# A change to a kernel

A Trainium2 kernel in Tile for eight cores. Each change is traced through the code before it is run; then its result is given, and at the end why.

## The inputs

From the reference program:

~~~python
D_MODEL = 1024
BATCH = 1
SEQ = 512
DEPTH = 1
GRID_W = 64
CTX_LEN = 256
D_CONV = 1024
CONV_WIDTH = 31
N_HEADS = 8
QK_NOPE = 128
QK_ROPE = 64
V_DIM = 128
Q_LORA = 384
KV_LORA = 256
ROPE_THETA = 10000.0
Q_BLOCK = 128
ATTN_SCALE = (QK_NOPE + QK_ROPE) ** -0.5
D_FF = ((8 * D_MODEL // 3 + 255) // 256) * 256
EPS = 1e-6
_OFF_Q = 2 * D_CONV
_OFF_KV = _OFF_Q + Q_LORA
_OFF_KR = _OFF_KV + KV_LORA
_OFF_GATE = _OFF_KR + QK_ROPE
D_IN = _OFF_GATE + 2 * D_MODEL
kernel_name = "hybrid_conformer_mla_dit_block"
_first_inputs = setup_float32
_narrow_inputs = setup_float32
~~~

The reference program's inputs, by name, type and shape, before any split over the cores:

~~~text
x: bfloat16 [1, 512, 1024]
c: bfloat16 [1, 1024]
ctx: bfloat16 [1, 256, 1024]
c_ctx: bfloat16 [1024]
w_mod: bfloat16 [1, 1024, 6144]
b_mod: bfloat16 [1, 6144]
g_mix: bfloat16 [1, 1024]
g_ffn: bfloat16 [1, 1024]
w_in: bfloat16 [1, 1024, 4800]
g_q: bfloat16 [1, 384]
g_kv: bfloat16 [1, 256]
w_uq: bfloat16 [1, 384, 1536]
w_ukv: bfloat16 [1, 256, 2048]
w_o_mla: bfloat16 [1, 1024, 1024]
w_dw: bfloat16 [1, 31, 1024]
b_dw: bfloat16 [1, 1024]
ln_g: bfloat16 [1, 1024]
ln_b: bfloat16 [1, 1024]
w_pw: bfloat16 [1, 1024, 1024]
w_out: bfloat16 [1, 1024, 1024]
w_13: bfloat16 [1, 1024, 5632]
w_2: bfloat16 [1, 2816, 1024]
g_final: bfloat16 [1024]
~~~

## The kernel

This version passes the check below.

~~~python
import numpy as np
import concourse.bass as bass
import concourse.tile as tile
from concourse import mybir
BF = mybir.dt.bfloat16
H = mybir.dt.float16
F32 = mybir.dt.float32
AF = mybir.ActivationFunctionType
OP = mybir.AluOpType
AX = mybir.AxisListType
G = [list(range(8))]
P = 128
EPS = 1e-6
SCALE = 192.0 ** -0.5
ALL = ("core_a", "core_b", "hbm")
def input_shard_spec():
    return {
        "x": (None, ("core_a", "core_b"), None), "ctx": (None, ("core_a", "core_b"), None),
        "b_dw": (None, ALL),
        "w_dw": (None, None, ALL), "w_uq": (None, None, ALL), "w_ukv": (None, None, ALL),
    }
def _tables():
    tok = np.arange(512)
    inv = 10000.0 ** (-np.arange(0, 32, 2, dtype=np.float64) / 32.0)
    ang = np.zeros((64, 512))
    sgn = np.zeros((64, 1))
    for i in range(64):
        pos = tok // 64 if i < 32 else tok % 64
        ang[i] = pos * inv[i % 16]
        sgn[i] = -1.0 if (i % 32) < 16 else 1.0
    cs = np.concatenate([np.cos(ang), np.sin(ang) * sgn], axis=0)
    perm = np.zeros((128, 128))
    for i in range(64):
        perm[i, i] = 1.0
        perm[i ^ 16, 64 + i] = 1.0
    dup = np.zeros((128, 128))
    for i in range(64):
        for a in (0, 64):
            for b in (0, 64):
                dup[a + i, b + i] = 1.0
    big = np.concatenate([np.eye(128), perm, dup, cs], axis=1).astype(np.float16)
    flags = np.zeros((8, 128, 4), np.float32)
    for r in range(8):
        m = 1.0 - r % 2
        flags[r, :, 0] = m
        flags[r, :, 1] = 1.0 - m
        flags[r, :, 2] = 1.0 / 384 if r % 2 == 0 else 1.0 / 256
    return big, flags.reshape(1024, 4)
def kernel(tc: tile.TileContext, ins: dict, outs: list) -> None:
    nc = tc.nc
    v, act, pe, gp, sp = nc.vector, nc.scalar, nc.tensor, nc.gpsimd, nc.sync
    from contextlib import ExitStack
    es = ExitStack()
    es.enter_context(nc.allow_non_contiguous_dma("strided weight slices"))
    es.enter_context(nc.allow_low_precision("16-bit activations"))
    big_np, flag_np = _tables()
    cdram = nc.inline_tensor(big_np, name="ctab")
    fdram = nc.inline_tensor(flag_np, name="ftab")
    pool = es.enter_context(tc.sbuf_pool(name="sb", bufs=1))
    share = {"wm01": "B", "h2E0": "B", "wag": "C", "h2E2": "C", "hxE": "A", "yE": "A",
             "wl": "E", "x1E": "E", "yn": "f0", "x2": "f0", "ye": "f1", "h2": "f1",
             "latEx": "L", "wm24": "L", "w2": "w2", "hE0": "kp", "hE1": "krr", "hE2": "kn", "hh0": "vv", "hh1": "xn", "hh2": "cn", "m1": "sg",
             "ot": "w_out", "accP": "m2", "accPb": "uc2", "tmp0": "f0", "tmp1": "f1", "tmp2": "xn", "tmp3": "cn", "riE": "ct", "h2E1": "xt", "h2s": "w_o_mla", "yE": "w_pw", "x1b": "diag"}
    def T(shape, dt, name):
        return pool.tile(shape, dt, name=name, tag=share.get(name, name))
    def xchg(dst, src, stream, pat="R p f -> S p R f", a2a=False):
        with tc.collective(replica_groups=G, shared_outs=[dst], sems=1, stream=stream) as cc:
            (recv,) = cc.sems
            kw = {"rearrange" if a2a else "repeat": pat}
            inc = cc.remote_dma_broadcast_einops(dst, src, remote_sem=recv, **kw)
            cc.wait_inc(recv, inc, acquire=[dst])
    class Group:
        def __init__(self, outs, stream):
            self.cm = tc.collective(replica_groups=G, shared_outs=outs, sems=len(outs), stream=stream)
            self.cc = self.cm.__enter__()
            self.sems = list(self.cc.sems)
        def send(self, dst, src, pat="R p f -> S p R f", a2a=False):
            kw = {"rearrange" if a2a else "repeat": pat}
            sem = self.sems.pop(0)
            inc = self.cc.remote_dma_broadcast_einops(dst, src, remote_sem=sem, **kw)
            self.cc.wait_inc(sem, inc, acquire=[dst])
        def close(self):
            self.cm.__exit__(None, None, None)
    A2A = "R p S f -> S p R f"
    row = lambda ap: ap.flatten().rearrange("(a b) -> a b", b=P)
    ms = tc.manual_schedule(engines={mybir.EngineType.PE, mybir.EngineType.Activation, mybir.EngineType.DVE, mybir.EngineType.SP, mybir.EngineType.Pool})
    es.enter_context(ms)
    I32 = mybir.dt.int32
    epst = T([P, 1], F32, "epst")
    c2 = T([P, 2, 8], BF, "c2")
    xt = T([P, 1024], BF, "xt")
    ct = T([64, 1024], BF, "ct")
    ctab = T([P, 896], H, "ctab")
    vecA = T([61, P], BF, "vecA")
    vecC = T([64, P], BF, "vecC")
    fl = T([P, 4], F32, "fl")
    ident, perm, dup, csq = ctab[:, 0:P], ctab[0:64, P:2 * P], ctab[:, 2 * P:3 * P], ctab[:, 384:896]
    sp.dma_start(out=xt[:], in_=ins["x"][0])
    act.dma_start(out=c2[:, 0, :], in_=ins["c"][0].rearrange("(p k) -> p k", p=P))
    act.dma_start(out=c2[:, 1, :], in_=ins["c_ctx"][:].rearrange("(p k) -> p k", p=P))
    act.dma_start(out=ct[:], in_=ins["ctx"][0])
    act.preload_act_table_set("natural_log_exp_and_others")
    pid = sp.partition_id()
    c_id = pid % 2
    wmv = ins["w_mod"][0].rearrange("(p k) c -> p k c", p=P)
    winv = ins["w_in"][0].rearrange("(k p) c -> p k c", p=P)
    wm01 = T([P, 8, 256], BF, "wm01")
    sp.dma_start(out=wm01[:], in_=wmv[:, :, bass.ds(pid * 256, 256)])
    sp.dma_start(out=vecA[0:48, :], in_=row(ins["b_mod"][:, :]))
    sp.dma_start(out=vecA[48:56, :], in_=row(ins["g_mix"][:, :]))
    sp.dma_start(out=vecA[56:59, :], in_=row(ins["g_q"][:, :]))
    sp.dma_start(out=vecA[59:61, :], in_=row(ins["g_kv"][:, :]))
    sp.dma_start(out=fl[:], in_=fdram[bass.ds(pid * P, P), :])
    wl = T([P, 8, 384], BF, "wl")
    for k in (0, 2):
        sp.dma_start(out=wl[:, k:k + 2], in_=winv[:, k:k + 2, bass.ds(2048 + c_id * 384, 384)])
    v.memset(epst[:], EPS)
    ones = T([P, P], BF, "ones")
    v.memset(ones[:], 1.0)
    ss = T([P, 2], F32, "ss")
    rs = T([P, 2], F32, "rs")
    v.memset(ss[:], 1.0)
    gt = T([P, 3], F32, "gt")
    v.memset(gt[:], 1.0)
    up = T([P, 542], BF, "up")
    gp.memset(up[:], 0.0)
    kp = T([P, 768], H, "kp")
    gp.memset(kp[64:128, 512:768], 0.0)
    pidv = v.partition_id()
    tv = pidv // 2
    cv = pidv % 2
    def rsqrt(dst, src, scale):
        act.activation(dst, src, AF.Ln, scale=scale, bias=epst[:])
        act.activation(dst, dst, AF.Exp, scale=-0.5)
    wz = T([P, 512], BF, "wz")
    v.memset(wz[:], 0.0)
    def warm(n, tag):
        w = pp.tile([P, 512], F32, name="wrm", tag=tag, bufs=1)
        for _ in range(n):
            pe.matmul(w[:], wz[:, 0:P], wz[:], start=True, stop=True)
    psA = tc.psum_pool(name="psA", bufs=1)
    pp = psA.__enter__()
    small = lambda shape, dt, name: pp.tile(shape, dt, name=name, tag="small", bufs=1)
    xn = T([P, 1024], H, "xn")
    cn = T([64, 1024], H, "cn")
    ce = T([P, 16], F32, "ce")
    c2f = c2[:].rearrange("p j k -> p (j k)")
    v.tensor_scalar(ce[:], c2f, -80.0, None, OP.max)
    act.activation(ce[:], ce[:], AF.Exp, scale=-1.0)
    act.dma_start(out=ctab[:], in_=cdram[:, :])
    v.scalar_tensor_tensor(xn[:], xt[:], 1.0, xt[:], OP.mult, OP.mult, accum_out=ss[:, 0:1])
    act.activation(rs[:, 0:1], ss[:, 0:1], AF.Ln, scale=1.0 / 1024, bias=epst[:])
    act.activation(rs[:, 0:1], rs[:, 0:1], AF.Exp, scale=-0.5)
    v.tensor_scalar(ce[:], ce[:], 1.0, None, OP.add)
    v.reciprocal(ce[:], ce[:])
    sc = T([P, 8, 2], BF, "sc")
    v.tensor_tensor(sc[:].rearrange("p k j -> p j k"), ce[:].rearrange("p (j k) -> p j k", j=2), c2[:], OP.mult)
    act.activation(cn[:], ct[:], AF.Square, accum_out=ss[0:64, 1:2])
    act.activation(rs[:, 1:2], ss[:, 1:2], AF.Ln, scale=1.0 / 1024, bias=epst[:])
    act.activation(rs[:, 1:2], rs[:, 1:2], AF.Exp, scale=-0.5)
    v.tensor_scalar(xn[:], xt[:], rs[:, 0:1], None, OP.mult)
    v.tensor_copy(wl[0:1, 4, 0:1], xn[0:1, 0:1])
    sp.dma_start(out=wl[:, 4:8], in_=winv[:, 4:8, bass.ds(2048 + c_id * 384, 384)])
    wag = T([P, 2, 8, P], BF, "wag")
    for i in (1, 0):
        sp.dma_start(out=wag[:, i], in_=winv[:, :, bass.ds(i * 1024 + pid * P, P)])
    warm(4, "lp0")
    mp = small([P, 4], F32, "mp")
    for h in range(2):
        for k in range(8):
            pe.matmul(mp[:, 2 * h:2 * h + 2], wm01[:, k, h * P:(h + 1) * P], sc[:, k, :], start=(k == 0), stop=(k == 7))
    md = T([P, 4], F32, "md")
    v.tensor_copy(md[:], mp[:])
    mdE = T([P, 8, 4], F32, "mdE")
    xchg(mdE[:], md[:], "m")
    v.tensor_scalar(cn[:], ct[:], rs[0:64, 1:2], None, OP.mult)
    sp.dma_start(out=vecC[0:31, :], in_=ins["w_dw"][0])
    sp.dma_start(out=vecC[31:32, :], in_=ins["b_dw"][:, :])
    for i, n in enumerate(["g_ffn", "ln_g", "ln_b"]):
        act.dma_start(out=vecC[32 + 8 * i:40 + 8 * i, :], in_=row(ins[n][:, :]))
    act.dma_start(out=vecC[56:64, :], in_=row(ins["g_final"][:]))
    idb = T([P, P], BF, "idb")
    v.tensor_copy(idb[:], ident)
    xTp = [pp.tile([P, 4, P], H, name=f"xTp{i}") for i in range(2)]
    cTp = [pp.tile([P, 5 - 2 * i, 64], H, name=f"cTp{i}") for i in range(2)]
    for k in range(8):
        pe.transpose(xTp[k // 4][:, k % 4, :], xn[:, k * P:(k + 1) * P], ident)
    vpA = small([P, 61], BF, "vpA")
    pe.transpose(vpA[:], vecA[:], idb[0:61, 0:61])
    vA = T([P, 61], F32, "vA")
    v.tensor_copy(vA[:], vpA[:])
    warm(2, "lp1")
    for k in range(8):
        pe.transpose(cTp[k // 5][:, k % 5, :], cn[:, k * P:(k + 1) * P], ctab[0:64, 0:64])
    warm(2, "lp2")
    b1 = T([P, 8], F32, "b1")
    v.tensor_scalar(b1[:], vA[:, 8:16], 1.0, None, OP.add)
    mdv = mdE[:].rearrange("p r (h j) -> p (r h) j", h=2)
    bc2 = lambda ap: ap.unsqueeze(2).broadcast_to([P, 8, 2])
    tA = T([P, 8, 2], F32, "tA")
    tB = T([P, 8, 2], F32, "tB")
    v.tensor_tensor(tA[:], mdv[:, 8:16, :], bc2(b1[:]), OP.add)
    v.tensor_tensor(tB[:], mdv[:, 0:8, :], bc2(vA[:, 0:8]), OP.add)
    v.tensor_tensor(tA[:], tA[:], bc2(vA[:, 48:56]), OP.mult)
    wuq = T([P, 3, 192], BF, "wuq")
    wukv = T([P, 2, 256], BF, "wukv")
    hx = T([P, 8, 192], H, "hx")
    hxo = T([P, 512], H, "hxo")
    hxE = T([P, 8, 512], H, "hxE")
    wg = T([P, 8, 256], BF, "wg")
    mod_v = lambda out, src, k, j: v.tensor_scalar(out, src, tA[:, k, j:j + 1], tB[:, k, j:j + 1], OP.mult, OP.add)
    mod_a = lambda out, src, k, j: act.activation(out, src, AF.Identity, scale=tA[:, k, j:j + 1], bias=tB[:, k, j:j + 1])
    gr = Group([hxE[:, :, 0:256], hxE[:, :, 256:512]], "h")
    def own_half(i):
        v.tensor_copy(hxo[:, 256 * i:256 * i + 256].rearrange("p (k f) -> p k f", k=4), hx[:, 4 * i:4 * i + 4, bass.ds(cv * 64, 64)])
        gr.send(hxE[:, :, 256 * i:256 * i + 256], hxo[:, 256 * i:256 * i + 256])
    for k in range(4):
        mod_v(hx[:, k, 0:128], xTp[0][:, k, :], k, 0)
        mod_a(hx[:, 4 + k, 0:128], xTp[1][:, k, :], 4 + k, 0)
    own_half(0)
    for k in range(5):
        mod_v(hx[:, k, 128:192], cTp[0][:, k, :], k, 1)
        if k < 3:
            mod_a(hx[:, 5 + k, 128:192], cTp[1][:, k, :], 5 + k, 1)
        if k == 1:
            own_half(1)
    gr.close()
    for w in (wuq[0:1, 0, 0:1], wukv[0:1, 0, 0:1], wg[0:1, 0, 0:1]):
        v.tensor_copy(w, hxo[0:1, 511:512])
    sp.dma_start(out=wukv[:], in_=ins["w_ukv"][0].rearrange("(k p) c -> p k c", p=P))
    sp.dma_start(out=wuq[:], in_=ins["w_uq"][0].rearrange("(k p) c -> p k c", p=P))
    sp.dma_start(out=wg[:, 0:4], in_=winv[:, 0:4, bass.ds(2752 + pid * 256, 256)])
    gs = T([P, 3], F32, "gs")
    v.tensor_copy(gt[:, 0:2], vA[:, 59:61])
    v.tensor_scalar(gt[:], gt[:], fl[:, 1:2], None, OP.mult)
    v.scalar_tensor_tensor(gs[:], vA[:, 56:59], fl[:, 0:1], gt[:], OP.mult, OP.add)
    hxv = hxE[:].rearrange("p r (k f) -> p k r f", k=8)
    lps = [pp.tile([P, 192], F32, name=f"lp{j}", tag=f"lp{j}") for j in range(3)]
    for k in (0, 1, 5, 2, 6, 3, 4, 7):
        for j in range(3):
            pe.matmul(lps[j][:], wl[:, k, j * P:(j + 1) * P], hx[:, k, :], start=(k == 0), stop=(k == 7))
    xrp = pp.tile([P, 8, P], BF, name="xrp", tag="cTp1")
    for k in range(8):
        pe.transpose(xrp[:, k, :], xt[:, k * P:(k + 1) * P], idb[:])
    lsq = T([P, 3, 192], BF, "lsq")
    act.activation(lsq[:, 0, :], lps[0][:], AF.Square)
    act.activation(lsq[:, 1, :], lps[1][:], AF.Square)
    act.activation(lsq[:, 2, :], lps[2][:], AF.Square, scale=fl[:, 0:1])
    lsp = small([P, 192], F32, "lsp")
    for j in range(3):
        pe.matmul(lsp[:], ones[:], lsq[:, j, :], start=(j == 0), stop=(j == 2))
    lr = T([P, 192], F32, "lr")
    lrh = T([P, 192], H, "lrh")
    lr2 = T([P, 192], H, "lr2")
    act.activation(lr[:], lsp[:], AF.Ln, scale=fl[:, 2:3], bias=epst[:])
    act.activation(lrh[:], lr[:], AF.Exp, scale=-0.5)
    lg = T([P, 3, 192], H, "lg")
    for j in range(3):
        v.tensor_scalar(lg[:, j, :], lps[j][:], gs[:, j:j + 1], None, OP.mult)
    latx = T([P, 3, 128], H, "latx")
    latc = T([P, 3, 64], H, "latc")
    latEx = T([P, 8, 384], H, "latEx")
    latEc = T([P, 8, 192], H, "latEc")
    v.tensor_scalar(lr2[:], lrh[:], fl[:, 0:1], fl[:, 1:2], OP.mult, OP.add)
    gr = Group([latEx[:], latEc[:]], "l")
    for dst, e, c0, c1 in ((latx, latEx, 0, 128), (latc, latEc, 128, 192)):
        v.tensor_tensor(dst[:, 0:2, :], lg[:, 0:2, c0:c1], lrh[:, c0:c1].unsqueeze(1).broadcast_to([P, 2, c1 - c0]), OP.mult)
        v.tensor_tensor(dst[:, 2, :], lg[:, 2, c0:c1], lr2[:, c0:c1], OP.mult)
        gr.send(e[:], dst[:].rearrange("p j f -> p (j f)"))
    gr.close()
    us = T([P, 8, 128], BF, "us")
    attE = T([P, 8, 64], BF, "attE")
    gE = T([P, 8, 128], H, "gE")
    md2E = T([P, 32], F32, "md2E")
    gr = Group([us[:, :, 0:64], md2E[:].rearrange("p (r f) -> p r f", r=8), attE[:], gE[:]], "c")
    lvx = latEx[:].rearrange("p (t g) (j f) -> p g j t f", g=2, j=3)
    lvc = latEc[:].rearrange("p (t g) (j f) -> p g j t f", g=2, j=3)
    act.preload_act_table_set("exp_and_others")
    wsq = {n: T([P, 8, 1024], BF, n) for n in ("w_o_mla", "w_pw", "w_out")}
    wm24 = T([P, 8, 512], BF, "wm24")
    w13 = T([P, 8, 2, 384], BF, "w13")
    w2 = T([P, 22, 512], BF, "w2")
    f0 = nc.s_assert_within(pid * 384 - ((pid + 1) // 8) * 256, 0, 2432)
    pieces = {"wg": (wg[0:1, 4, 0:1], wg[:, 4:8], winv[:, 4:8, bass.ds(2752 + pid * 256, 256)]),
              "m24a": (wm24[0:1, 0, 0:1], wm24[:, 0:4], wmv[:, 0:4, bass.ds(2048 + pid * 512, 512)]),
              "m24b": (wm24[0:1, 4, 0:1], wm24[:, 4:8], wmv[:, 4:8, bass.ds(2048 + pid * 512, 512)])}
    for a_, n in (("o", "w_o_mla"), ("p", "w_pw"), ("t", "w_out")):
        wv = ins[n][0].rearrange("(k p) c -> p k c", p=P)
        for i in range(4):
            pieces[f"{a_}{i}"] = (wsq[n][0:1, 2 * i, 0:1], wsq[n][:, 2 * i:2 * i + 2, :], wv[:, 2 * i:2 * i + 2, :])
    w13v = ins["w_13"][0].rearrange("(k p) (h c) -> p k h c", p=P, h=2)
    for i, (k0, k1) in enumerate(((0, 4), (4, 6), (6, 8))):
        for h in range(2):
            pieces[f"f{2 * i + h}"] = (w13[0:1, k0, h, 0:1], w13[:, k0:k1, h, :], w13v[:, k0:k1, h, bass.ds(f0, 384)])
    w2v = ins["w_2"][0].rearrange("(t p) c -> p t c", p=P)
    for m in range(3):
        for i, ts in enumerate((slice(m, m + 10, 3), slice(m + 12, m + 19, 3))):
            for h in range(2):
                pieces[f"d{4 * m + 2 * i + h}"] = (w2[0:1, ts.start, h * 256:h * 256 + 1], w2[:, ts, h * 256:h * 256 + 256],
                                                  w2v[:, ts, bass.ds(c_id * 256 + h * 512, 256)])
    for h in range(2):
        pieces[f"d{12 + h}"] = (w2[0:1, 21, h * 256:h * 256 + 1], w2[:, 21, h * 256:h * 256 + 256], w2v[:, 21, bass.ds(c_id * 256 + h * 512, 256)])
    g, dst, sr = pieces.pop("o1")
    for k in range(2):
        pieces[f"o1{'ab'[k]}"] = (wsq["w_o_mla"][0:1, 2 + k, 0:1], dst[:, k], sr[:, k])
    def load(src, names, gates=9):
        for i, n in enumerate(names.split()):
            g, dst, sr = pieces.pop(n)
            if i < gates:
                v.tensor_copy(g, src)
            sp.dma_start(out=dst, in_=sr)
    load(latc[0:1, 0, 0:1], "wg p0")
    xres = T([P, 8, 64], BF, "xres")
    v.tensor_copy(xres[:], xrp[:, :, bass.ds(cv * 64, 64)])
    gps = pp.tile([P, 512], F32, name="gps", tag="xTp0")
    aps = pp.tile([P, 512], F32, name="aps", tag="xTp1")
    sg = T([P, 512], F32, "sg")
    sgt = T([P, 8, 2, 64], H, "sgt")
    for w, p in ((wag[:, 1], gps), (wag[:, 0], aps)):
        for k in range(8):
            pe.matmul(p[:], w[:, k, :], hxv[:, k], start=(k == 0), stop=(k == 7))
        if p is gps:
            vpC = small([P, 64], BF, "vpC")
            pe.transpose(vpC[:], vecC[:], idb[0:64, 0:64])
            act.activation(sg[:], gps[:], AF.Tanh, scale=0.5)
    vC = T([P, 64], F32, "vC")
    v.tensor_copy(vC[:], vpC[:])
    hw = T([P, 31], F32, "hw")
    v.tensor_scalar(hw[:], vC[:, 0:31], 0.5, None, OP.mult)
    lnh = T([P, 16], F32, "lnh")
    v.tensor_scalar(lnh[:], vC[:, 40:56], 0.5, None, OP.mult)
    wur = T([P, 3, 128], BF, "wur")
    v.tensor_copy(wur[:, :, 0:64], wuq[:, :, 128:192])
    for s in range(2):
        for h in range(2):
            d0, s0 = 64 + s * 32 + h * 16, 128 + s * 32 + (1 - h) * 16
            v.tensor_copy(wur[:, :, d0:d0 + 16], wuq[:, :, s0:s0 + 16])
    diag = T([P, 31, P], BF, "diag")
    TA, TD = range(20, 27), range(27, 31)
    for j in range(20):
        if j % 3 == 2:
            act.activation(diag[:, j, :], idb[:], AF.Copy, scale=hw[:, j:j + 1])
        else:
            (gp if j % 3 == 0 and j < 12 else v).tensor_scalar(diag[:, j, :], idb[:], hw[:, j:j + 1], None, OP.mult)
    v.scalar_tensor_tensor(up[:, 15:527], sg[:], 1.0, aps[:], OP.add, OP.mult)
    psA.__exit__(None, None, None)
    psB = tc.psum_pool(name="psB", bufs=1, reuse_waits="tile")
    pp = psB.__enter__()
    PS = lambda: pp.tile([P, 512], F32, name="ps", tag="ps", bufs=2)
    PSS = lambda: pp.tile([P, 1024], F32, name="S", tag="S", bufs=2)
    accP = T([P, 512], F32, "accP")
    accPb = T([P, 512], BF, "accPb")
    tmps = [T([P, 512], F32, f"tmp{i}") for i in range(4)]
    def prod(i):
        j = TA[i]
        act.activation((accP if i == 0 else tmps[i % 4])[:], up[:, j:j + 512], AF.Copy, scale=hw[:, j:j + 1])
        if i:
            gp.tensor_tensor((accPb if i == 6 else accP)[:], accP[:], tmps[i % 4][:], OP.add)
    for i in range(3):
        prod(i)
    cps = []
    def conv(j0, j1):
        for j in range(j0, j1):
            pe.matmul(cps[0][:], diag[:, j, :], up[:, j:j + 512], start=(j == 0), stop=False)
    qn = T([P, 512], H, "qn")
    qr = T([P, 512], H, "qr")
    kn = T([P, 768], H, "kn")
    krr = T([P, 768], H, "krr")
    vv = T([P, 6, P], H, "vv")
    ckv = T([P, 2, 256], H, "ckv")
    p0 = PS()
    pe.matmul(p0[:], perm, lvx[0:64, 1, 2, :, :], start=True, stop=True)
    v.tensor_tensor(kp[:, 0:512], p0[:], csq, OP.mult)
    load(kp[0:1, 0:1], "p1")
    p3 = PS()
    for j in range(3):
        pe.matmul(p3[:], wur[:, j, :], lvx[:, 0, j, :, :], start=(j == 0), stop=(j == 2))
    v.scalar_tensor_tensor(qr[:], p3[:], SCALE, csq, OP.mult, OP.mult)
    v.tensor_copy(kp[0:64, 512:768].rearrange("p (t f) -> p t f", t=4), lvc[0:64, 1, 2, :, :])
    p1 = PSS()
    for j in range(2):
        pe.matmul(p1[:, 0:512], wukv[:, j, 0:128], lvx[:, 1, j, :, :], start=(j == 0), stop=(j == 1))
    for j in range(2):
        pe.matmul(p1[:, 512:768], wukv[:, j, 0:128], lvc[:, 1, j, :, :], start=(j == 0), stop=(j == 1))
    act.activation(kn[:], p1[:, 0:768], AF.Copy)
    prod(3)
    p5 = PSS()
    pe.matmul(p5[:, 0:512], dup, kp[:, 0:512], start=True, stop=True)
    pe.matmul(p5[:, 512:768], dup, kp[:, 512:768], start=True, stop=True)
    p2 = PS()
    for j in range(3):
        pe.matmul(p2[:], wuq[:, j, 0:128], lvx[:, 0, j, :, :], start=(j == 0), stop=(j == 2))
    act.activation(qn[:], p2[:], AF.Copy, scale=SCALE)
    v.tensor_copy(krr[:, 0:512], p5[:, 0:512])
    v.tensor_copy(krr[:, 512:768], p5[:, 512:768])
    v.tensor_copy(ckv[:].rearrange("p j (t f) -> p j t f", t=4), lvc[:, 1, 0:2, :, :])
    load(qr[0:1, 0:1], "p2 p3")
    cps.append(pp.tile([P, 512], F32, name="cp", tag="cp"))
    p6 = PSS()
    for t in range(6):
        for j in range(2):
            lhs = lvx[:, 1, j, t, :] if t < 4 else ckv[:, j, (t - 4) * P:(t - 3) * P]
            pe.matmul(p6[:, t * P:(t + 1) * P], lhs, wukv[:, j, 128:256], start=(j == 0), stop=(j == 1))
    act.activation(vv[:].rearrange("p t d -> p (t d)"), p6[:, 0:768], AF.Copy)
    gps2 = {}
    def gates(h, k0, k1):
        if k0 == 0:
            gps2[h] = pp.tile([P, 512], F32, name="gp", tag="cp") if h == 2 else PSS()
        for k in range(k0, k1):
            pe.matmul(gps2[h][:, 0:512], wg[:, k, h * P:(h + 1) * P], hxv[:, k], start=(k == 0), stop=(k == 7))
    def sigm(h):
        act.activation(sgt[:, :, h, :], gps2[h][:, 0:512].rearrange("p (s f) -> p s f", s=8), AF.Tanh, scale=0.5)
    accD = T([P, 512], F32, "accD")
    def tap(eng, acc, j, first):
        if first:
            eng.tensor_scalar(acc[:], up[:, j:j + 512], hw[:, j:j + 1], None, OP.mult)
        else:
            eng.scalar_tensor_tensor(acc[:], up[:, j:j + 512], hw[:, j:j + 1], acc[:], OP.mult, OP.add)
    att = T([P, 512], BF, "att")
    nm = T([P, 4], F32, "nm")
    sm = T([P, 4], F32, "sm")
    Ss, prs, pTs = {}, {}, {}
    def scores(t):
        qs = slice(t * P, (t + 1) * P)
        S = Ss[t] = PSS()
        for n0, n1 in ((0, 512), (512, 768)):
            pe.matmul(S[:, n0:n1], qn[:, qs], kn[:, n0:n1], start=True, stop=False)
            pe.matmul(S[:, n0:n1], qr[:, qs], krr[:, n0:n1], start=False, stop=True)
    def smax(t):
        v.reduce_max(nm[:, t:t + 1], Ss[t][:, 0:768], axis=AX.X, negate=True)
        prs[t] = pool.tile([P, 768], H, name="pr", tag="pr", bufs=3)
        act.activation(prs[t][:], Ss[t][:, 0:768], AF.Exp, bias=nm[:, t:t + 1], accum_out=sm[:, t:t + 1])
    def snorm(t):
        v.reciprocal(sm[:, t:t + 1], sm[:, t:t + 1])
        v.tensor_scalar(prs[t][:], prs[t][:], sm[:, t:t + 1], None, OP.mult)
    def trans(t):
        pT = pp.tile([P, 6, P], H, name="pT", tag="pT", bufs=1)
        for j in range(6):
            pe.transpose(pT[:, j, :], prs[t][:, j * P:(j + 1) * P], ident)
        pTs[t] = pool.tile([P, 6, P], H, name="pTs", tag="pTs", bufs=2)
        act.activation(pTs[t][:], pT[:], AF.Copy)
    os = {}
    def values(t, part=None):
        if part is not True:
            os[t] = PS()
            for j in range(6):
                pe.matmul(os[t][:, 0:P], vv[:, j, :], pTs[t][:, j, :], start=(j == 0), stop=(j == 5))
        if part is not False:
            v.tensor_copy(att[:, t * P:(t + 1) * P], os[t][:, 0:P])
    B64 = lambda ap, n=8: ap.unsqueeze(1).broadcast_to([P, n, 64])
    K2 = [slice(0, 4), slice(4, 8)]
    uc = T([P, 512], BF, "uc")
    mean = T([P, 64], F32, "mean")
    msq = T([P, 64], F32, "msq")
    var = T([P, 64], F32, "var")
    rstd = T([P, 64], F32, "rstd")
    yn = T([P, 8, 64], F32, "yn")
    ye = T([P, 8, 64], F32, "ye")
    yv = T([P, 8, 64], BF, "yv")
    lnk = lambda c, i: lnh[:, c + 4 * i:c + 4 * i + 4].unsqueeze(2).broadcast_to([P, 4, 64])
    def ln_step(n, i):
        b, op = ((B64(rstd[:], 4), OP.mult), (lnk(0, i), OP.mult), (lnk(8, i), OP.add))[n]
        v.tensor_tensor(yn[:, K2[i]], yn[:, K2[i]], b, op)
    prod(4)
    scores(0)
    smax(0)
    scores(1)
    prod(5)
    load(nm[0:1, 0:1], "m24a")
    smax(1)
    load(nm[0:1, 1:2], "m24b")
    prod(6)
    conv(0, 6)
    tap(v, accD, TD[0], True)
    tap(v, accD, TD[1], False)
    scores(2)
    snorm(0)
    load(sm[0:1, 0:1], "o0")
    act.preload_act_table_set("natural_log_exp_and_others")
    smax(2)
    conv(6, 11)
    snorm(1)
    load(sm[0:1, 1:2], "o1a", 1)
    tap(v, accD, TD[2], False)
    tap(v, accD, TD[3], False)
    conv(11, 20)
    pe.matmul(cps[0][:], idb[:], accPb[:], start=False, stop=True)
    v.scalar_tensor_tensor(uc[:], cps[0][:], vC[:, 31:32], accD[:], OP.add, OP.add)
    gr.send(us[:, :, 0:64], uc[:].rearrange("p (s f) -> p s f", s=8), A2A, True)
    load(uc[0:1, 0:1], "o1b o2 o3", 1)
    trans(0)
    scores(3)
    smax(3)
    trans(1)
    values(0)
    mp2 = pp.tile([P, 512], F32, name="mp2", tag="cp")
    for q in range(4):
        for k in range(8):
            pe.matmul(mp2[:, q:q + 1], wm24[:, k, q * P:(q + 1) * P], sc[:, k, 0:1], start=(k == 0), stop=(k == 7))
    md2 = T([P, 4], F32, "md2")
    gates(0, 0, 1)
    v.tensor_tensor(us[:, :, 64:128], us[:, :, 0:64], us[:, :, 0:64], OP.mult)
    load(us[0:1, 0, 64:65], "t0 t1 t2")
    stp = PS()
    for k in range(8):
        pe.matmul(stp[:, 0:128], ones[:], us[:, k, :], start=(k == 0), stop=(k == 7))
    snorm(2)
    trans(2)
    values(1, False)
    v.tensor_scalar(mean[:], stp[:, 0:64], 1.0 / 1024, None, OP.mult)
    v.tensor_tensor(msq[:], mean[:], mean[:], OP.mult)
    v.scalar_tensor_tensor(var[:], stp[:, 64:128], 1.0 / 1024, msq[:], OP.mult, OP.subtract)
    v.tensor_scalar(var[:], var[:], 0.0, None, OP.max)
    for i in range(2):
        gp.tensor_tensor(yn[:, K2[i]], us[:, K2[i], 0:64], B64(mean[:], 4), OP.subtract)
    rsqrt(rstd[:], var[:], 1.0)
    values(1, True)
    snorm(3)
    gates(0, 1, 8)
    act.preload_act_table_set("exp_and_others")
    trans(3)
    values(2, False)
    gates(1, 0, 4)
    for n in range(3):
        for i in range(2):
            ln_step(n, i)
    values(2, True)
    values(3, False)
    gates(1, 4, 8)
    for i in range(2):
        act.activation(ye[:, K2[i]], yn[:, K2[i]], AF.Tanh)
        v.scalar_tensor_tensor(yv[:, K2[i]], ye[:, K2[i]], 1.0, yn[:, K2[i]], OP.add, OP.mult)
    values(3, True)
    v.tensor_copy(md2[:], mp2[:, 0:4])
    gr.send(attE[:], att[:].rearrange("p (s f) -> p s f", s=8), A2A, True)
    sigm(0)
    sigm(1)
    gr.send(gE[:], sgt[:].rearrange("p s h f -> p s (h f)"), A2A, True)
    load(sgt[0:1, 7, 1, 63:64], "t3 f0 f1")
    act.preload_act_table_set("natural_log_exp_and_others")
    gr.send(md2E[:].rearrange("p (r f) -> p r f", r=8), md2[:])
    gr.close()
    def proj(w, rhs, ms, alloc=None):
        p = (alloc or PS)()
        for i, m in enumerate(ms):
            for k in range(8):
                pe.matmul(p[:, i * 64:(i + 1) * 64], w[:, k, m * P:(m + 1) * P], rhs[:, k, :], start=(k == 0), stop=(k == 7))
        return p[:, 0:len(ms) * 64].rearrange("p (m f) -> p m f", f=64)
    gv = gE[:].rearrange("p r (h f) -> p (r h) f", h=2)
    m1 = T([P, 8, 64], F32, "m1")
    m2 = T([P, 8, 64], F32, "m2")
    mg = T([P, 8, 64], BF, "mg")
    yc = proj(wsq["w_pw"], yv, range(8), PSS)
    v.scalar_tensor_tensor(m2[:], gv[:, 0:8, :], 1.0, yc, OP.add, OP.mult)
    load(m2[0:1, 0, 0:1], "f2 f3", 1)
    for k0, k1 in ((0, 4), (4, 6), (6, 8)):
        ks = slice(k0, k1)
        ym = proj(wsq["w_o_mla"], attE, range(k0, k1), PSS if k0 == 0 else PS)
        v.scalar_tensor_tensor(m1[:, ks], gv[:, 8 + k0:8 + k1, :], 1.0, ym, OP.add, OP.mult)
        v.tensor_tensor(mg[:, ks], m2[:, ks], m1[:, ks], OP.add)
    mod = T([P, 32], F32, "mod")
    v.tensor_tensor(mod[:], md2E[:], vA[:, 16:48], OP.add)
    mx2 = T([P, 8], F32, "mx2")
    v.tensor_scalar(mx2[:], mod[:, 0:8], 0.5, None, OP.mult)
    A2 = T([P, 8], F32, "A2")
    v.scalar_tensor_tensor(A2[:], mod[:, 16:24], 1.0, vC[:, 32:40], OP.add, OP.mult)
    x1 = T([P, 8, 64], F32, "x1")
    x1q = T([P, 8, 64], BF, "x1q")
    sh = T([P, 8], BF, "sh")
    v.tensor_copy(sh[:], mod[:, 8:16])
    QS = [(0, 4), (4, 6), (6, 8)]
    hb = [T([P, (k1 - k0) * 64], BF, f"hb{i}") for i, (k0, k1) in enumerate(QS)]
    h2E = [T([P, 8, (k1 - k0) * 64], BF, f"h2E{i}") for i, (k0, k1) in enumerate(QS)]
    riE = T([P, 8, 64], F32, "riE")
    gr = Group([e[:] for e in h2E] + [riE[:]], "x0")
    for i, (k0, k1) in enumerate(QS):
        n = k1 - k0
        xo = (PSS if i < 2 else PS)()
        pe.matmul(xo[:, 0:n * 64], wz[:, 0:P], wz[:, 0:n * 64], start=True, stop=False)
        for k in range(8):
            for m in range(k0, k1):
                pe.matmul(xo[:, (m - k0) * 64:(m - k0 + 1) * 64], wsq["w_out"][:, k, m * P:(m + 1) * P], mg[:, k, :], start=False, stop=(k == 7 and m == k1 - 1))
        for k in range(k0, k1):
            c = slice((k - k0) * 64, (k - k0 + 1) * 64)
            v.scalar_tensor_tensor(x1[:, k], xo[:, c], mx2[:, k:k + 1], xres[:, k], OP.mult, OP.add)
            act.activation(hb[i][:, c], x1[:, k], AF.Copy, scale=A2[:, k:k + 1])
            if k == 7:
                load(x1[0:1, 7, 0:1], "f4 f5", 1)
        gr.send(h2E[i][:], hb[i][:])
    act.activation(x1q[:], x1[:], AF.Square)
    bwt = pp.tile([P, 12], F32, name="bw", tag="cp")
    bws = [bwt[:, 0:6], bwt[:, 6:12]]
    bwh = T([P, 6], F32, "bwh")
    bwS = T([P, 6], F32, "bwS")
    MC = [(0, 128), (128, 256), (256, 384)]
    def bias(i):
        k0, k1 = QS[i]
        for m, (m0, m1_) in enumerate(MC):
            for h in range(2):
                for k in range(k0, k1):
                    pe.matmul(bws[i][:, 2 * m + h:2 * m + h + 1], w13[:, k, h, m0:m1_], sh[:, k:k + 1], start=(k == k0), stop=(k == k1 - 1))
    bias(0)
    warm(4, "pT")
    bias(1)
    v.tensor_copy(bwh[:], bws[0])
    v.tensor_tensor(bwh[:], bwh[:], bws[1], OP.add)
    rp = PS()
    for k in range(8):
        pe.matmul(rp[:, 0:64], ones[:], x1q[:, k, :], start=(k == 0), stop=(k == 7))
    ri = T([P, 64], F32, "ri")
    rsqrt(ri[:], rp[:, 0:64], 1.0 / 1024)
    gr.send(riE[:], ri[:])
    gr.close()
    load(ri[0:1, 0:1], "d0 d1 d2 d3 d4 d5 d6 d7", 1)
    x1b = T([P, 4, 2, 256], BF, "x1b")
    act.preload_act_table(AF.Silu)
    for t in range(4):
        act.activation(x1b[:, t].rearrange("p c (h f) -> p c h f", h=2), x1[:].rearrange("p (h c j) f -> p c h (j f)", h=2, c=2), AF.Copy)
    psB.__exit__(None, None, None)
    psC = tc.psum_pool(name="psC", bufs=1, reuse_waits="tile")
    pp = psC.__enter__()
    ab = {m: [pp.tile([P, 512], F32, name=f"ab{m}{h}", tag=f"b{2 * m + h}") for h in range(2)] for m in (2, 0, 1)}
    rvs = [h2E[i][:].rearrange("p r (k f) -> p k r f", k=k1 - k0) for i, (k0, k1) in enumerate(QS)]
    h2s = T([P, 8, 8, 64], BF, "h2s")
    def hidden(m):
        m0, m1_ = MC[m]
        if m == 0:
            bw2 = pp.tile([P, 6], F32, name="bw2", tag="s1p")
            bws.append(bw2[:])
        steps = [(h, k) for h in range(2) for k in range(8)] if m == 2 else [(h, k) for i in range(3) for h in range(2) for k in range(*QS[i])]
        for h, k in steps:
            i = (k >= 4) + (k >= 6)
            if (m, h, k) == (0, 0, 6):
                bias(2)
            pe.matmul(ab[m][h][0:m1_ - m0, :], w13[:, k, h, m0:m1_], h2s[:, k] if m == 2 else rvs[i][:, k - QS[i][0]],
                      start=(k == 0), stop=(k == 7))
    rif = riE[:].rearrange("p r f -> p (r f)")
    def scaled(eng, ks):
        for k in ks:
            i = (k >= 4) + (k >= 6)
            eng.tensor_tensor(h2s[:, k], rvs[i][:, k - QS[i][0]], riE[:], OP.mult)
    hidden(0)
    v.tensor_tensor(bwS[:], bwh[:], bws[2], OP.add)
    hidden(1)
    scaled(v, (0, 1))
    scaled(gp, (4, 5, 6, 7))
    hE = [T([P, 8, 128], BF, f"hE{m}") for m in range(3)]
    x1E = T([P, 8, 256], BF, "x1E")
    gr = Group([hE[0][:], hE[1][:], x1E[:], hE[2][:]], "x1")
    for m, (m0, m1_) in enumerate(MC):
        n = m1_ - m0
        ta = pool.tile([P, 512], F32, name="ta", tag="accD", bufs=1)
        tb = pool.tile([P, 512], F32, name="tb", tag="m2", bufs=1)
        sa = pool.tile([P, 512], BF, name="sa", tag="sa", bufs=1)
        if m < 2:
            v.tensor_tensor(ta[0:n], ab[m][0][0:n, :], rif[0:n], OP.mult)
            v.tensor_tensor(tb[0:n], ab[m][1][0:n, :], rif[0:n], OP.mult)
        else:
            ta, tb = ab[m]
        act.activation(sa[0:n], ta[0:n, :], AF.Silu, bias=bwS[0:n, 2 * m:2 * m + 1])
        hh = T([P, 4, 2, 128], BF, f"hh{m}")
        r4 = lambda ap: ap.rearrange("p (t f) -> p t f", t=4)
        v.scalar_tensor_tensor(hh[0:n, :, 0, :], r4(tb[0:n, :]), bwS[0:n, 2 * m + 1:2 * m + 2], r4(sa[0:n]), OP.add, OP.mult)
        v.tensor_copy(hh[0:n, :, 1, :], hh[0:n, :, 0, :])
        gr.send(hE[m][0:n], hh[0:n].rearrange("p t c f -> p (t c) f"), A2A, True)
        if m == 0:
            load(hh[0:1, 0, 1, 0:1], "d8 d9 d10 d11 d12 d13", 1)
            scaled(v, (2, 3))
            hidden(2)
        if m == 1:
            gr.send(x1E[:], x1b[:].rearrange("p t c f -> p (t c) f"), A2A, True)
        if m == 2:
            act.preload_act_table_set("natural_log_exp_and_others")
    gr.close()
    x1P = T([P, 2, 4, 64], BF, "x1P")
    v.tensor_copy(x1P[:].rearrange("p c k f -> p c (k f)"), x1E[:, bass.ds(2 * tv, 2), :])
    m5s = T([P, 4], F32, "m5s")
    gf = T([P, 4], F32, "gf")
    v.tensor_copy(m5s[:].rearrange("p (h j) -> p h j", h=2), mod[:, 24:32].rearrange("p (h e) -> p h e", h=2)[:, :, bass.ds(2 * cv, 2)])
    v.tensor_copy(gf[:].rearrange("p (h j) -> p h j", h=2), vC[:, 56:64].rearrange("p (h e) -> p h e", h=2)[:, :, bass.ds(2 * cv, 2)])
    z = [pp.tile([P, P], F32, name=f"z{j}", tag=f"b{j}") for j in range(4)]
    TILES = [range(7), range(8), (0, 1, 2, 3, 4, 5, 7)]
    def down(j, m0, m1_):
        for m in range(m0, m1_):
            for r in TILES[m]:
                t = 3 * r + m if r < 7 else 19 + m
                pe.matmul(z[j][:], w2[:, t, j * P:(j + 1) * P], hE[m][:, r, :], start=(t == 0), stop=(m == 2 and r == 7))
    x2 = T([P, 4, P], F32, "x2")
    x2q = T([P, 4, P], BF, "x2q")
    yf = T([P, 4, P], BF, "yf")
    s1p = pp.tile([P, 1], F32, name="s1p", tag="s1p")
    yp = [pp.tile([P, n, P], BF, name=f"yp{i}", tag=t) for i, (n, t) in enumerate(((1, "yp"), (1, "b4"), (1, "b5"), (1, "b0")))]
    ys = T([P, 512], BF, "ys")
    yE = T([P, 8, 512], BF, "yE")
    s1 = T([P, 1], F32, "s1")
    s1E = T([P, 8, 1], F32, "s1E")
    gr = Group([yE[:, :, 0:P], yE[:, :, P:2 * P], s1E[:], yE[:, :, 2 * P:3 * P], yE[:, :, 3 * P:]], "x2")
    def resid(j):
        v.scalar_tensor_tensor(x2[:, j].rearrange("p (c f) -> p c f", c=2), z[j][:].rearrange("p (c f) -> p c f", c=2),
                               m5s[:, j:j + 1], x1P[:, :, j, :], OP.mult, OP.add)
    def scale(j):
        act.activation(yf[:, j], x2[:, j], AF.Copy, scale=gf[:, j:j + 1])
    def square(j):
        if j < 3:
            gp.tensor_tensor(x2q[:, j], x2[:, j], x2[:, j], OP.mult)
        else:
            act.activation(x2q[:, j], x2[:, j], AF.Square)
    def sums(j):
        pe.matmul(s1p[:], x2q[:, j], ones[:, 0:1], start=(j == 0), stop=(j == 3))
    def turn(j):
        pe.transpose(yp[j][:, 0, :], yf[:, j], idb[:])
        v.tensor_copy(ys[:, j * P:(j + 1) * P], yp[j][:, 0, :])
    def send(j):
        gr.send(yE[:, :, j * P:(j + 1) * P], ys[:, j * P:(j + 1) * P])
    for j, m in ((0, 0), (1, 0), (0, 1), (1, 1), (2, 0), (2, 1), (3, 0), (0, 2)):
        down(j, m, m + 1)
    resid(0)
    scale(0)
    square(0)
    down(3, 1, 2)
    down(1, 2, 3)
    resid(1)
    turn(0)
    send(0)
    scale(1)
    square(1)
    down(2, 2, 3)
    resid(2)
    scale(2)
    square(2)
    down(3, 2, 3)
    resid(3)
    turn(1)
    send(1)
    square(3)
    scale(3)
    for j in range(3):
        sums(j)
    turn(2)
    sums(3)
    v.tensor_copy(s1[:], s1p[:])
    gr.send(s1E[:], s1[:])
    send(2)
    turn(3)
    send(3)
    gr.close()
    fr = T([P, 4], F32, "fr")
    v.reduce_sum(fr[:], s1E[:].rearrange("p (t c) o -> p t (c o)", c=2), axis=AX.X)
    rsqrt(fr[:], fr[:], 1.0 / 1024)
    ot = T([P, 4, 1024], BF, "ot")
    ov = outs[0][0].rearrange("(t p) d -> p t d", p=P)
    for i in range(2):
        c = slice(256 * i, 256 * i + 256)
        d = slice(512 * i, 512 * i + 512)
        for t in (0, 3, 1, 2):
            src = yE[:, 2 * t:2 * t + 2, c]
            dst = ot[:, t, d].rearrange("p (c f) -> p c f", c=2)
            if t == 3:
                act.activation(dst, src, AF.Copy, scale=fr[:, t:t + 1])
            else:
                v.tensor_scalar(dst, src, fr[:, t:t + 1], None, OP.mult)
        for t in (0, 1, 3, 2):
            sp.dma_start(out=ov[:, t, d], in_=ot[:, t, d])
    psC.__exit__(None, None, None)
    es.close()
~~~

## The check

Each version is built for the chip and then run in the instruction-level simulator with its race detector on. The run must end, and the outputs must be finite and agree with the reference within bounds. A version can fail by a data race, a semaphore race, a deadlock, NaN or inf, wrong values, a read of memory that it has not written, or a refusal by the build. The simulator fills memory that was never written with NaN and refuses most reads of bytes that still belong to an earlier tile. Tile gives a tile its slot at its first write; tiles of one tag take their slots in the order in which the code first writes them, while other ready work may be reordered; a deadlock over slots is found when the kernel is built.

## Change 1, to the kernel above

~~~diff
--- before.py
+++ after.py
@@ -309,7 +309,7 @@
             if i < gates:
                 v.tensor_copy(g, src)
             sp.dma_start(out=dst, in_=sr)
-    load(latc[0:1, 0, 0:1], "wg p0")
+    load(latc[0:1, 0, 0:1], "m24a m24b")
     xres = T([P, 8, 64], BF, "xres")
     v.tensor_copy(xres[:], xrp[:, :, bass.ds(cv * 64, 64)])
     gps = pp.tile([P, 512], F32, name="gps", tag="xTp0")
@@ -336,8 +336,8 @@
             d0, s0 = 64 + s * 32 + h * 16, 128 + s * 32 + (1 - h) * 16
             v.tensor_copy(wur[:, :, d0:d0 + 16], wuq[:, :, s0:s0 + 16])
     diag = T([P, 31, P], BF, "diag")
-    TA, TD = range(20, 27), range(27, 31)
-    for j in range(20):
+    TA, TD = range(19, 27), range(27, 31)
+    for j in range(19):
         if j % 3 == 2:
             act.activation(diag[:, j, :], idb[:], AF.Copy, scale=hw[:, j:j + 1])
         else:
@@ -355,7 +355,7 @@
         j = TA[i]
         act.activation((accP if i == 0 else tmps[i % 4])[:], up[:, j:j + 512], AF.Copy, scale=hw[:, j:j + 1])
         if i:
-            gp.tensor_tensor((accPb if i == 6 else accP)[:], accP[:], tmps[i % 4][:], OP.add)
+            gp.tensor_tensor((accPb if i == 7 else accP)[:], accP[:], tmps[i % 4][:], OP.add)
     for i in range(3):
         prod(i)
     cps = []
@@ -371,7 +371,7 @@
     p0 = PS()
     pe.matmul(p0[:], perm, lvx[0:64, 1, 2, :, :], start=True, stop=True)
     v.tensor_tensor(kp[:, 0:512], p0[:], csq, OP.mult)
-    load(kp[0:1, 0:1], "p1")
+    load(kp[0:1, 0:1], "wg p0")
     p3 = PS()
     for j in range(3):
         pe.matmul(p3[:], wur[:, j, :], lvx[:, 0, j, :, :], start=(j == 0), stop=(j == 2))
@@ -387,6 +387,14 @@
     p5 = PSS()
     pe.matmul(p5[:, 0:512], dup, kp[:, 0:512], start=True, stop=True)
     pe.matmul(p5[:, 512:768], dup, kp[:, 512:768], start=True, stop=True)
+    mp2 = pp.tile([P, 4], F32, name="mp2", tag="cp")
+    md2 = T([P, 4], F32, "md2")
+    def shifts(k0, k1):
+        if k0 == 0:
+            pe.matmul(mp2[:], wz[:, 0:P], wz[:, 0:4], start=True, stop=False)
+        for k in range(k0, k1):
+            for q in range(4):
+                pe.matmul(mp2[:, q:q + 1], wm24[:, k, q * P:(q + 1) * P], sc[:, k, 0:1], start=False, stop=(k == 7 and q == 3))
     p2 = PS()
     for j in range(3):
         pe.matmul(p2[:], wuq[:, j, 0:128], lvx[:, 0, j, :, :], start=(j == 0), stop=(j == 2))
@@ -394,8 +402,8 @@
     v.tensor_copy(krr[:, 0:512], p5[:, 0:512])
     v.tensor_copy(krr[:, 512:768], p5[:, 512:768])
     v.tensor_copy(ckv[:].rearrange("p j (t f) -> p j t f", t=4), lvc[:, 1, 0:2, :, :])
-    load(qr[0:1, 0:1], "p2 p3")
-    cps.append(pp.tile([P, 512], F32, name="cp", tag="cp"))
+    load(qr[0:1, 0:1], "p1")
+    shifts(0, 4)
     p6 = PSS()
     for t in range(6):
         for j in range(2):
@@ -464,11 +472,14 @@
     prod(4)
     scores(0)
     smax(0)
+    shifts(4, 8)
+    v.tensor_copy(md2[:], mp2[:])
+    cps.append(pp.tile([P, 512], F32, name="cp", tag="cp"))
     scores(1)
     prod(5)
-    load(nm[0:1, 0:1], "m24a")
+    load(nm[0:1, 0:1], "p2")
     smax(1)
-    load(nm[0:1, 1:2], "m24b")
+    load(nm[0:1, 1:2], "p3")
     prod(6)
     conv(0, 6)
     tap(v, accD, TD[0], True)
@@ -476,6 +487,7 @@
     scores(2)
     snorm(0)
     load(sm[0:1, 0:1], "o0")
+    prod(7)
     act.preload_act_table_set("natural_log_exp_and_others")
     smax(2)
     conv(6, 11)
@@ -483,7 +495,7 @@
     load(sm[0:1, 1:2], "o1a", 1)
     tap(v, accD, TD[2], False)
     tap(v, accD, TD[3], False)
-    conv(11, 20)
+    conv(11, 19)
     pe.matmul(cps[0][:], idb[:], accPb[:], start=False, stop=True)
     v.scalar_tensor_tensor(uc[:], cps[0][:], vC[:, 31:32], accD[:], OP.add, OP.add)
     gr.send(us[:, :, 0:64], uc[:].rearrange("p (s f) -> p s f", s=8), A2A, True)
@@ -493,11 +505,6 @@
     smax(3)
     trans(1)
     values(0)
-    mp2 = pp.tile([P, 512], F32, name="mp2", tag="cp")
-    for q in range(4):
-        for k in range(8):
-            pe.matmul(mp2[:, q:q + 1], wm24[:, k, q * P:(q + 1) * P], sc[:, k, 0:1], start=(k == 0), stop=(k == 7))
-    md2 = T([P, 4], F32, "md2")
     gates(0, 0, 1)
     v.tensor_tensor(us[:, :, 64:128], us[:, :, 0:64], us[:, :, 0:64], OP.mult)
     load(us[0:1, 0, 64:65], "t0 t1 t2")
@@ -531,7 +538,6 @@
         act.activation(ye[:, K2[i]], yn[:, K2[i]], AF.Tanh)
         v.scalar_tensor_tensor(yv[:, K2[i]], ye[:, K2[i]], 1.0, yn[:, K2[i]], OP.add, OP.mult)
     values(3, True)
-    v.tensor_copy(md2[:], mp2[:, 0:4])
     gr.send(attE[:], att[:].rearrange("p (s f) -> p s f", s=8), A2A, True)
     sigm(0)
     sigm(1)
~~~

### Trace

1. The hunks in order.
 - The first `load` now names "m24a m24b" in place of "wg p0". It writes `wm24` (SBUF tag from `share`) through a DVE gate and an SP DMA.
 - `TA` becomes `range(19, 27)` and the `diag` loop runs 19 times.
 - `prod` selects `accPb` at `i == 7`.
 - The load after `kp` becomes "wg p0".
 - `mp2` moves up as `[P, 4]` F32, PSUM tag "cp". `md2` moves with it, and `shifts(k0, k1)` is new.
 - The load after `ckv` becomes "p1". `shifts(0, 4)` takes the place of `cps.append`.
 - After `smax(0)` come `shifts(4, 8)`, the `md2` copy and `cps.append`. The next loads become "p2" and "p3".
 - `prod(7)` is added, and `conv(11, 20)` becomes `conv(11, 19)`.
 - The old `mp2` block and the old `md2` copy go.

2. Which slot does `wm24` take? `T` passes `tag=share.get(name, name)`, and `share` holds `"latEx": "L", "wm24": "L"`. The pool is opened with `bufs=1`, so tag "L" has one slot. `latEx` needs 8*384*2 = 6144 bytes per partition and `wm24` 8*512*2 = 8192, so the slot is 8192 bytes and the two tiles take turns in it. The diff leaves `share` alone.

3. Who first writes each? `latEx` is written by the "l" group: `gr.send(e[:], ...)`, closed before `wm24` is created. `wm24` is first written by the gate `v.tensor_copy(wm24[0:1, 0, 0:1], latc[0:1, 0, 0:1])`, since entry "m24a" has i = 0 < 9. That DVE copy takes the slot, so it must wait until every accessor of `latEx` has finished.

4. Who still reads `latEx` after that line? The view is `lvx = latEx[:].rearrange(...)`. Its readers are `p0` (`lvx[0:64, 1, 2, :, :]`), `p3` (`lvx[:, 0, j, :, :]`, j = 0..2), `p1` (`lvx[:, 1, j, :, :]`), `p2`, and `p6`, whose `lhs = lvx[:, 1, j, t, :]` runs for t = 0..3. All are PE matmuls written after the new load. In the old order "m24a" was gated by `nm[0:1, 0:1]` after `scores(1)`, when `p6` already stood earlier in the PE stream.

5. Can those PE reads finish while DVE stands at the gate? `manual_schedule` lists DVE, PE, SP, Activation and Pool, so each stream is kept as written. After the gate, DVE still owes:
 - the `xres` copy, which reads `xrp`;
 - `v.tensor_copy(vC[:], vpC[:])`, then `hw`;
 - the `wur` copies;
 - `v.scalar_tensor_tensor(up[:, 15:527], ...)`;
 - `v.tensor_tensor(kp[:, 0:512], p0[:], csq, OP.mult)`.
 
 The matmul `p3` has `wur[:, j, :]` as its stationary operand. `wur` is written only by DVE copies behind the gate, and `p3` itself reads `latEx`. So the gate waits for `p3`, `p3` waits for `wur`, and `wur` waits behind the gate. The cycle is closed.

6. Is there a second one on PE? `shifts(0, 4)` reads `wm24[:, k, ...]` for k = 0..3 and stands before `p6` in the PE stream. `p6` reads `lvx` at (t, j) = (0, 0) through (3, 1). `wm24` cannot be loaded before `p6` releases `latEx`, and `p6` cannot issue before `shifts(0, 4)`. The Trainium skill states that MATMULs start and complete in program order, and only LDWEIGHTS is pulled ahead. So even a DVE gate slid later would leave PE blocked in its written order.

7. Could the slot be handed over early, giving a stale read instead? That would need `wm24` to take the bytes while `lvx` reads remain. Tile's release of a tile depends on all its accessors, so the later `lvx` readers hold the slot. The wait is what results, rather than an overwrite.

8. The SP queue: the two `wm24` DMAs stand ahead of "wg p0", so they would stall those loads too. This only lengthens the blockage.

9. Do the remaining edits hold? Taps: 19 in `diag` (0..18), 8 in `TA` (19..26), 4 in `TD` (27..30), together 31. `prod(0)` writes `accP` with j = 19; `prod(3)` uses `tmps[3]`; `prod(7)` uses `tmps[3]` with j = 26 and writes `accPb`. It stands before the matmul `pe.matmul(cps[0][:], idb[:], accPb[:], ...)`. `conv` runs (0,6), (6,11), (11,19), covering 0..18.

10. Accumulation in `mp2`: one zero matmul `start=True` over 4 columns, `wz` being zero. Then 32 matmuls with `start=False` add into those columns, so no second `first_mm` clears the bank. Operands: `wz[:, 0:P]` is [128,128] and `wz[:, 0:4]` is [128,4], both BF, which is legal. `sc[:, k, 0:1]` is written long before.

11. PSUM tag "cp": `mp2` comes first, is read by `v.tensor_copy(md2[:], mp2[:])`, and then `cp` is first written by `conv(0, 6)`. The order fits. Banks: "ps" 2, "S" 2×2, "cp" 1, "pT" 1 make 8, unchanged. `md2` is written before its `gr.send`, and the removed copy carried only the wait on `mp2`, which the moved copy keeps.

12. Piece names: "wg", "p0", "p1", "p2", "p3", "m24a" and "m24b" are each popped once, so no lookup fails.

13. The certain fault is the early first write of `wm24` into the single slot of tag "L" while `latEx` has PE readers still to come. One of those readers, `p3`, depends on DVE work behind that write, and `p6` stands behind `shifts(0, 4)`. The cycle does not depend on timing. The forecast is a deadlock over the slot, most likely reported when the kernel is built.

Verdict before the run: it deadlocks (chance of passing: 3 in 100).

### Result

The version deadlocked.

~~~text
concourse.bass_interp.DeadlockException: Deadlock detected!
Tile wm24_362 (needed by I-392, InstTensorCopy from kernel.py::310) is waiting for a slot of tag 'L' of pool 'sb' (bufs=1); all of that tag's slots are held by latEx_337.
If the tiles on a line above must be live at the same time, raise bufs= for their tag or give some of them another tag.
Core 0, ins I-393, InstDMACopy from kernel.py::311 deadlocked waiting for instruction I-392, InstTensorCopy from kernel.py::310 to complete in instruction I-393
Core 0, ins I-394, InstTensorCopy from kernel.py::310 deadlocked waiting for instruction I-392, InstTensorCopy from kernel.py::310 to start in instruction I-394
Core 0, ins I-395, InstDMACopy from kernel.py::311 deadlocked waiting for instruction I-394, InstTensorCopy from kernel.py::310 to complete in instruction I-395
Core 0, ins I-395, InstDMACopy from kernel.py::311 deadlocked waiting for instruction I-393, InstDMACopy from kernel.py::311 to start in instruction I-395
Core 0, ins I-397, InstTensorCopy from kernel.py::314 deadlocked waiting for instruction I-394, InstTensorCopy from kernel.py::310 to start in instruction I-397
Core 0, ins I-422, InstTensorCopy from kernel.py::327 deadlocked waiting for instruction I-397, InstTensorCopy from kernel.py::314 to start in instruction I-422
Core 0, ins I-424, InstTensorScalarPtr from kernel.py::329 deadlocked waiting for instruction I-422, InstTensorCopy from kernel.py::327 to complete in instruction I-424
Core 0, ins I-426, InstTensorScalarPtr from kernel.py::331 deadlocked waiting for instruction I-422, InstTensorCopy from kernel.py::327 to complete in instruction I-426
Core 0, ins I-426, InstTensorScalarPtr from kernel.py::331 deadlocked waiting for instruction I-424, InstTensorScalarPtr from kernel.py::329 to start in instruction I-426
Core 0, ins I-428, InstTensorCopy from kernel.py::333 deadlocked waiting for inst
~~~

## Trying a fix

Steps 2 to 5 and 13 found this: `wm24_362` at I-392 waits for the slot of tag 'L' held by `latEx_337`. `wm24` needs a slot dead by then: tag "E", whose `wl` had its last reads in the `lps` matmuls that `latc` already depends on.

~~~diff
--- before.py
+++ after.py
@@ -60,5 +60,5 @@
     share = {"wm01": "B", "h2E0": "B", "wag": "C", "h2E2": "C", "hxE": "A", "yE": "A",
              "wl": "E", "x1E": "E", "yn": "f0", "x2": "f0", "ye": "f1", "h2": "f1",
-             "latEx": "L", "wm24": "L", "w2": "w2", "hE0": "kp", "hE1": "krr", "hE2": "kn", "hh0": "vv", "hh1": "xn", "hh2": "cn", "m1": "sg",
+             "latEx": "L", "wm24": "E", "w2": "w2", "hE0": "kp", "hE1": "krr", "hE2": "kn", "hh0": "vv", "hh1": "xn", "hh2": "cn", "m1": "sg",
              "ot": "w_out", "accP": "m2", "accPb": "uc2", "tmp0": "f0", "tmp1": "f1", "tmp2": "xn", "tmp3": "cn", "riE": "ct", "h2E1": "xt", "h2s": "w_o_mla", "yE": "w_pw", "x1b": "diag"}
     def T(shape, dt, name):
~~~

The gate at I-392 then waits only for finished readers of `wl`, and `latEx` keeps "L" through `p6`. Tag "E" grows from 6144 to 8192 bytes while "L" shrinks from 8192 to 6144, so the total stays. `x1E` takes "E" long after `shifts(4, 8)`. The remaining risk is a fault hidden so far in the moved `mp2` accumulation, its bank "cp", or the eighth tap; steps 9 to 11 recount cleanly, so a pass is likely. Chance of passing: 91 in 100.

The patched version passed the check.

The pass confirms that `wm24` in tag "E" clears the deadlock; it says nothing of the moved `shifts` or the eighth tap by themselves, and the patched version was not run on a chip. The patch cures the fault for the check and gives up no line of the change; `x1E` now also waits for the readers of `wm24`. Tag "B", after `wm01`, is another place, untested, at 2048 bytes more in total.

## Why change 1 failed

The rule that decides the case comes from the message: a tile waits for a slot of its tag until the tile that holds it lets go, here with `bufs=1` and the readers of `latEx` still to come. One of them, `p3`, also reads `wur`, whose copies stand behind the gate on DVE, so neither the gate nor `p3` can go first. The printed message follows the DVE waits as far as line 333, the first `wur` copy; the link from there to `p3` is read from the code. Before the change "m24a" was loaded after `scores(1)`, when `p6` was already written and no reader of `latEx` stood behind the gate.

On a chip. The build stops while the instructions are being ordered, so no program exists and nothing reaches a chip.

The trace in hindsight. Step 5 decided it, with the slot of step 2 and the order of first writes in step 3, and the message confirms these two. The waits "to start" in the message bear out the kept DVE order that step 5 assumed.

The PE cycle of step 6 is not in the printed part of the message and was not run by itself. The patched version keeps `shifts(0, 4)` ahead of `p6` but lacks the cycle, since `wm24` no longer needs the slot of `latEx`.

The pass of the patched version, which differs only in the tag, agrees with the tap counts, the `mp2` accumulation, the "cp" order and the piece names of steps 9 to 12, taken together.

To carry over. When a load with a gate copy is moved earlier, look up the tag of its destination and list every access to the tile that holds the slot; each must be able to finish without anything that waits for the gate, be it work queued behind it on its engine or work that needs the loaded data.
